# Compression-branch operand layout rebuilt for both K and V, and NSA probability scaling opened to two engines

A Trainium2 kernel in Tile, reviewed for correctness before it was run.

## The reference

~~~python
import math
import jax, jax.numpy as jnp
from jax import lax
import numpy as np
D_MODEL = 1024
BATCH = 1
SEQ = 512
DEPTH = 1
HEAD_DIM = 64
DIFF_HEADS = 8
DIFF_VDIM = 2 * HEAD_DIM
NSA_HEADS = 16
NSA_GROUPS = 4
NSA_HPG = NSA_HEADS // NSA_GROUPS
CMP_BLOCK = 32
CMP_STRIDE = 16
CMP_HIDDEN = 256
SEL_BLOCK = 64
SEL_TOP = 16
WINDOW = 512
FORCED_SCORE = 1e4
D_FF = 4 * D_MODEL
ROPE_THETA = 10000.0
EPS = 1e-6
Q_BLOCK = 128
DIFF_QK = DIFF_HEADS * 2 * HEAD_DIM
DIFF_V = DIFF_HEADS * DIFF_VDIM
NSA_Q = NSA_HEADS * HEAD_DIM
NSA_KV = NSA_GROUPS * HEAD_DIM
NSA_GATE = NSA_HEADS * 3
MERGE_GATE = 2 * D_MODEL
COLUMN_SPLITS = (DIFF_QK, DIFF_QK, DIFF_V, NSA_Q, NSA_KV, NSA_KV, NSA_KV, NSA_KV, NSA_KV, NSA_KV, NSA_GATE, MERGE_GATE)
D_IN = DIFF_QK * 2 + DIFF_V + NSA_Q + 6 * NSA_KV + NSA_GATE + MERGE_GATE
kernel_name = "hybrid_diffattn_nsa_gated_block"
def rmsnorm(x, g):
    xf = x.astype(jnp.float32)
    y = xf * lax.rsqrt(jnp.mean(xf * xf, axis=-1, keepdims=True) + EPS)
    return (y * g.astype(jnp.float32)).astype(x.dtype)
def rope(x, pos):
    half = x.shape[-1] // 2
    inv_freq = ROPE_THETA ** (-jnp.arange(half, dtype=jnp.float32) / half)
    ang = pos.astype(jnp.float32)[:, None] * inv_freq[None, :]
    bshape = (1, ang.shape[0]) + (1,) * (x.ndim - 3) + (half,)
    cos = jnp.cos(ang).reshape(bshape)
    sin = jnp.sin(ang).reshape(bshape)
    xf = x.astype(jnp.float32)
    x1, x2 = xf[..., :half], xf[..., half:]
    return jnp.concatenate([x1 * cos - x2 * sin, x2 * cos + x1 * sin], axis=-1).astype(x.dtype)
def masked_softmax(s, mask):
    s = jnp.where(mask, s.astype(jnp.float32), -jnp.inf)
    m = jnp.max(s, axis=-1, keepdims=True)
    m = jnp.where(jnp.isfinite(m), m, 0.0)
    e = jnp.where(mask, jnp.exp(s - m), 0.0)
    return e / jnp.maximum(jnp.sum(e, axis=-1, keepdims=True), 1e-30)
def diff_attention(q, k, v, lam, lambda_init, subln_g):
    B, S, H, _, Dh = q.shape
    scale = Dh ** -0.5
    kpos = jnp.arange(S)
    def block(i):
        q0 = i * Q_BLOCK
        qb = lax.dynamic_slice_in_dim(q, q0, Q_BLOCK, axis=1)
        s = jnp.einsum('bqhcd,bkhcd->bhcqk', qb, k).astype(jnp.float32) * scale
        qpos = q0 + jnp.arange(Q_BLOCK)
        causal = kpos[None, :] <= qpos[:, None]
        p = jax.nn.softmax(jnp.where(causal, s, -jnp.inf), axis=-1)
        a = p[:, :, 0] - lam * p[:, :, 1]
        return jnp.einsum('bhqk,bkhe->bqhe', a.astype(v.dtype), v)
    o = lax.map(block, jnp.arange(S // Q_BLOCK))
    o = o.transpose(1, 0, 2, 3, 4).reshape(B, S, H, -1)
    o = rmsnorm(o, subln_g) * (1.0 - lambda_init)
    return o.reshape(B, S, H * o.shape[-1])
def compress(kv, pos_emb, w1, w2):
    B, S, G, Dh = kv.shape
    n_cmp = (S - CMP_BLOCK) // CMP_STRIDE + 1
    idx = jnp.arange(n_cmp)[:, None] * CMP_STRIDE + jnp.arange(CMP_BLOCK)[None, :]
    blocks = kv[:, idx] + pos_emb[None, None, :, None, :]
    blocks = blocks.transpose(0, 1, 3, 2, 4).reshape(B, n_cmp, G, CMP_BLOCK * Dh)
    return jax.nn.gelu(blocks @ w1) @ w2
def nsa_attention(q, k_cmp, v_cmp, k_slc, v_slc, k_win, v_win, gates):
    B, S, Hq, Dh = q.shape
    G, Hg = NSA_GROUPS, NSA_HPG
    scale = Dh ** -0.5
    dt = v_slc.dtype
    n_cmp = k_cmp.shape[1]
    n_sel = S // SEL_BLOCK
    n_top = min(SEL_TOP, n_sel)
    cmp_start = jnp.arange(n_cmp) * CMP_STRIDE
    cmp_end = cmp_start + CMP_BLOCK - 1
    sel_start = jnp.arange(n_sel) * SEL_BLOCK
    sel_ids = jnp.arange(n_sel)
    overlap = ((cmp_start[:, None] < sel_start[None, :] + SEL_BLOCK)
               & (cmp_end[:, None] >= sel_start[None, :])).astype(jnp.float32)
    k_blk = k_slc.reshape(B, n_sel, SEL_BLOCK, G, Dh).transpose(0, 3, 1, 2, 4)
    v_blk = v_slc.reshape(B, n_sel, SEL_BLOCK, G, Dh).transpose(0, 3, 1, 2, 4)
    kw_pad = jnp.pad(k_win, ((0, 0), (WINDOW, 0), (0, 0), (0, 0)))
    vw_pad = jnp.pad(v_win, ((0, 0), (WINDOW, 0), (0, 0), (0, 0)))
    b_idx = jnp.arange(B)[:, None, None, None]
    g_idx = jnp.arange(G)[None, :, None, None]
    def block(i):
        q0 = i * Q_BLOCK
        qpos = q0 + jnp.arange(Q_BLOCK)
        qb = lax.dynamic_slice_in_dim(q, q0, Q_BLOCK, axis=1).reshape(B, Q_BLOCK, G, Hg, Dh)
        gb = lax.dynamic_slice_in_dim(gates, q0, Q_BLOCK, axis=1)
        s = jnp.einsum('bqghd,bngd->bghqn', qb, k_cmp) * scale
        p_cmp = masked_softmax(s, cmp_end[None, :] <= qpos[:, None])
        o_cmp = jnp.einsum('bghqn,bngd->bqghd', p_cmp.astype(dt), v_cmp)
        imp = jnp.einsum('bghqn,nj->bgqj', p_cmp, overlap)
        cur = qpos // SEL_BLOCK
        forced = (sel_ids[None, :] == 0) | (sel_ids[None, :] == cur[:, None]) | (sel_ids[None, :] == cur[:, None] - 1)
        imp = jnp.where(forced, FORCED_SCORE, imp)
        imp = jnp.where(sel_start[None, :] <= qpos[:, None], imp, -jnp.inf)
        top_val, top_idx = lax.top_k(imp, n_top)
        sel_ok = jnp.isfinite(top_val)
        ks = k_blk[b_idx, g_idx, top_idx]
        vs = v_blk[b_idx, g_idx, top_idx]
        s = jnp.einsum('bqghd,bgqnld->bghqnl', qb, ks) * scale
        tok_pos = top_idx[..., None] * SEL_BLOCK + jnp.arange(SEL_BLOCK)
        m = sel_ok[..., None] & (tok_pos <= qpos[None, None, :, None, None])
        p = masked_softmax(s.reshape(B, G, Hg, Q_BLOCK, n_top * SEL_BLOCK),
                           m.reshape(B, G, 1, Q_BLOCK, n_top * SEL_BLOCK))
        p = p.reshape(B, G, Hg, Q_BLOCK, n_top, SEL_BLOCK)
        o_slc = jnp.einsum('bghqnl,bgqnld->bqghd', p.astype(dt), vs)
        kw = lax.dynamic_slice_in_dim(kw_pad, q0, WINDOW + Q_BLOCK, axis=1)
        vw = lax.dynamic_slice_in_dim(vw_pad, q0, WINDOW + Q_BLOCK, axis=1)
        kwpos = q0 - WINDOW + jnp.arange(WINDOW + Q_BLOCK)
        dist = qpos[:, None] - kwpos[None, :]
        s = jnp.einsum('bqghd,bkgd->bghqk', qb, kw) * scale
        p = masked_softmax(s, (dist >= 0) & (dist < WINDOW) & (kwpos[None, :] >= 0))
        o_win = jnp.einsum('bghqk,bkgd->bqghd', p.astype(dt), vw)
        shp = (B, Q_BLOCK, Hq, Dh)
        return (gb[..., 0:1] * o_cmp.reshape(shp) + gb[..., 1:2] * o_slc.reshape(shp)
                + gb[..., 2:3] * o_win.reshape(shp))
    o = lax.map(block, jnp.arange(S // Q_BLOCK))
    return o.transpose(1, 0, 2, 3, 4).reshape(B, S, Hq * Dh)
def setup_inputs(seed: int = 0) -> dict:
    key = jax.random.key(seed)
    k = jax.random.split(key, 26)
    f32 = jnp.float32
    nrm = lambda kk, shape, sc: jax.random.normal(kk, shape, f32) * sc
    gain = lambda kk, shape: 1.0 + 0.02 * jax.random.normal(kk, shape, f32)
    L = DEPTH
    return {
        "x": jax.random.normal(k[0], (BATCH, SEQ, D_MODEL), f32),
        "ln_mix_g": gain(k[1], (L, D_MODEL)),
        "w_in": nrm(k[2], (L, D_MODEL, D_IN), D_MODEL ** -0.5),
        "diff_q_norm_g": gain(k[3], (L, HEAD_DIM)),
        "diff_k_norm_g": gain(k[4], (L, HEAD_DIM)),
        "diff_lambda_q1": nrm(k[5], (L, HEAD_DIM), 0.1),
        "diff_lambda_k1": nrm(k[6], (L, HEAD_DIM), 0.1),
        "diff_lambda_q2": nrm(k[7], (L, HEAD_DIM), 0.1),
        "diff_lambda_k2": nrm(k[8], (L, HEAD_DIM), 0.1),
        "diff_subln_g": gain(k[9], (L, DIFF_VDIM)),
        "nsa_q_norm_g": gain(k[10], (L, HEAD_DIM)),
        "nsa_k_norm_g": gain(k[11], (L, 3, HEAD_DIM)),
        "cmp_pos_k": nrm(k[12], (L, CMP_BLOCK, HEAD_DIM), 0.1),
        "cmp_pos_v": nrm(k[13], (L, CMP_BLOCK, HEAD_DIM), 0.1),
        "cmp_k_w1": nrm(k[14], (L, CMP_BLOCK * HEAD_DIM, CMP_HIDDEN), (CMP_BLOCK * HEAD_DIM) ** -0.5),
        "cmp_k_w2": nrm(k[15], (L, CMP_HIDDEN, HEAD_DIM), CMP_HIDDEN ** -0.5),
        "cmp_v_w1": nrm(k[16], (L, CMP_BLOCK * HEAD_DIM, CMP_HIDDEN), (CMP_BLOCK * HEAD_DIM) ** -0.5),
        "cmp_v_w2": nrm(k[17], (L, CMP_HIDDEN, HEAD_DIM), CMP_HIDDEN ** -0.5),
        "w_proj_diff": nrm(k[18], (L, DIFF_V, D_MODEL), DIFF_V ** -0.5),
        "w_proj_nsa": nrm(k[19], (L, NSA_Q, D_MODEL), NSA_Q ** -0.5),
        "w_out": nrm(k[20], (L, D_MODEL, D_MODEL), D_MODEL ** -0.5),
        "ln_mlp_g": gain(k[21], (L, D_MODEL)),
        "w_mlp_up": nrm(k[22], (L, D_MODEL, D_FF), D_MODEL ** -0.5),
        "w_mlp_down": nrm(k[23], (L, D_FF, D_MODEL), D_FF ** -0.5),
    }
def reference(x, ln_mix_g, w_in, diff_q_norm_g, diff_k_norm_g, diff_lambda_q1, diff_lambda_k1,
              diff_lambda_q2, diff_lambda_k2, diff_subln_g, nsa_q_norm_g, nsa_k_norm_g,
              cmp_pos_k, cmp_pos_v, cmp_k_w1, cmp_k_w2, cmp_v_w1, cmp_v_w2,
              w_proj_diff, w_proj_nsa, w_out, ln_mlp_g, w_mlp_up, w_mlp_down):
    B, S, D = x.shape
    G = NSA_GROUPS
    pos = jnp.arange(S)
    n_cmp = (S - CMP_BLOCK) // CMP_STRIDE + 1
    cmp_center = jnp.arange(n_cmp) * CMP_STRIDE + (CMP_BLOCK - 1) / 2.0
    split_at = [int(c) for c in np.cumsum(COLUMN_SPLITS)[:-1]]
    for l in range(DEPTH):
        h = rmsnorm(x, ln_mix_g[l])
        proj = h @ w_in[l]
        (dq, dk, dv, nq, kc, vc, ksl, vsl, kwn, vwn, ng, mg) = jnp.split(proj, split_at, axis=-1)
        dq = rope(rmsnorm(dq.reshape(B, S, DIFF_HEADS, 2, HEAD_DIM), diff_q_norm_g[l]), pos)
        dk = rope(rmsnorm(dk.reshape(B, S, DIFF_HEADS, 2, HEAD_DIM), diff_k_norm_g[l]), pos)
        dv = dv.reshape(B, S, DIFF_HEADS, DIFF_VDIM)
        lambda_init = 0.8 - 0.6 * math.exp(-0.3 * l)
        lam = (jnp.exp(jnp.sum(diff_lambda_q1[l].astype(jnp.float32) * diff_lambda_k1[l].astype(jnp.float32)))
               - jnp.exp(jnp.sum(diff_lambda_q2[l].astype(jnp.float32) * diff_lambda_k2[l].astype(jnp.float32)))
               + lambda_init)
        y_diff = diff_attention(dq, dk, dv, lam, lambda_init, diff_subln_g[l])
        nq = rope(rmsnorm(nq.reshape(B, S, NSA_HEADS, HEAD_DIM), nsa_q_norm_g[l]), pos)
        k_cmp = compress(kc.reshape(B, S, G, HEAD_DIM), cmp_pos_k[l], cmp_k_w1[l], cmp_k_w2[l])
        k_cmp = rope(rmsnorm(k_cmp, nsa_k_norm_g[l, 0]), cmp_center)
        v_cmp = compress(vc.reshape(B, S, G, HEAD_DIM), cmp_pos_v[l], cmp_v_w1[l], cmp_v_w2[l])
        k_slc = rope(rmsnorm(ksl.reshape(B, S, G, HEAD_DIM), nsa_k_norm_g[l, 1]), pos)
        k_win = rope(rmsnorm(kwn.reshape(B, S, G, HEAD_DIM), nsa_k_norm_g[l, 2]), pos)
        nsa_gates = jax.nn.sigmoid(ng).reshape(B, S, NSA_HEADS, 3)
        y_nsa = nsa_attention(nq, k_cmp, v_cmp, k_slc, vsl.reshape(B, S, G, HEAD_DIM), k_win,
                              vwn.reshape(B, S, G, HEAD_DIM), nsa_gates)
        merge = jax.nn.sigmoid(mg).reshape(B, S, 2, D)
        mixed = merge[:, :, 0] * (y_diff @ w_proj_diff[l]) + merge[:, :, 1] * (y_nsa @ w_proj_nsa[l])
        x = x + mixed @ w_out[l]
        h = rmsnorm(x, ln_mlp_g[l])
        x = x + jnp.square(jax.nn.relu(h @ w_mlp_up[l])) @ w_mlp_down[l]
    return x
_drawn_inputs = setup_inputs
def setup_inputs(seed=0):
    import zlib
    import numpy as np
    out = dict(_drawn_inputs(seed))
    spreads = {}
    factors = {'ln_mix_g': 3.234,
     'diff_q_norm_g': 5.21,
     'diff_k_norm_g': 6.545,
     'diff_lambda_q1': 200.0,
     'diff_lambda_k2': 3.39,
     'diff_subln_g': 16.127,
     'nsa_q_norm_g': 8.0,
     'nsa_k_norm_g': 8.0,
     'cmp_pos_k': 8.0,
     'cmp_pos_v': 16.173,
     'ln_mlp_g': 9.109}
    for name, (base, spread) in spreads.items():
        noise = np.random.default_rng([zlib.crc32(name.encode()), seed]).standard_normal(out[name].shape)
        drawn = base * np.exp(spread * noise) if base else spread * noise
        out[name] = __import__('jax').numpy.asarray(drawn.astype(out[name].dtype))
    for name, factor in factors.items():
        out[name] = (out[name] * factor).astype(out[name].dtype)
    return out
~~~

## The kernel before

This version passed the check below.

Parts that the change does not touch are left out, as marked.

~~~python
import heapq
import math
from contextlib import ExitStack
import numpy as np
import concourse.bass as bass
import concourse.tile as tile
from concourse import mybir
from concourse._compat import with_exitstack
F32 = mybir.dt.float32
F32R = mybir.dt.float32r
AF = mybir.ActivationFunctionType
OP = mybir.AluOpType
AX = mybir.AxisListType
S = 512
D = 1024
NT = S // 128
KT = D // 128
DFF = 4096
HD = 64
EPS = 1e-6
NEG = -1e30
S_LAT, P_LAT, T_LAT = 1000, 4000, 2000
SLACK = 250
PIECE = 1e-3
C_DQ, C_DK, C_DV, C_NQ = 0, 1024, 2048, 3072
C_KC, C_VC, C_KSL, C_VSL, C_KWN, C_VWN = 4096, 4352, 4608, 4864, 5120, 5376
C_NG, C_MG = 5632, 5680
T_ID, T_MASK, T_COS, T_SIN, T_CC, T_CS, T_CM, T_RV = 0, 128, 640, 768, 896, 928, 960, 1088
T_END = 1089
# ... lines 30 to 48 left out
class Pe:
    def __init__(self, sched):
        self.now, self.sched = 0.0, sched
    def run(self, tasks):
# ... lines 53 to 70 left out
class Engine:
    def __init__(self, sched, name, eng):
        self.sched, self.name, self.eng = sched, name, eng
    def __getattr__(self, method):
        fn = getattr(self.eng, method)
        return lambda *a, **k: self.sched.note([(self.name, method, fn)], a, k)
class Pool:
    def __init__(self, sched, pool, space):
        self.sched, self.pool, self.space = sched, pool, space
    def tile(self, shape, dtype, tag=None, bufs=1, name=None):
        if tag is None:
            t = self.pool.tile(shape, dtype, bufs=bufs, name=name)
        else:
            t = self.pool.tile(shape, dtype, tag=tag, bufs=bufs, name=name)
# ... lines 85 to 94 left out
class Sched:
    LAT = {("PE", "ACT"): 197, ("PE", "DVE"): 197, ("ACT", "DVE"): 141, ("ACT", "PE"): 366, ("DVE", "ACT"): 128,
# ... lines 97 to 105 left out
    OWN = {"ACT": 142, "DVE": 127, "POOL": 102}
# ... lines 107 to 142 left out
    TWICE = ("tensor_tensor", "tensor_scalar", "scalar_tensor_tensor", "tensor_copy")
    def ported(self, eng, method, aps, k):
# ... lines 145 to 148 left out
        return eng == "DVE" and method in self.TWICE and not any(
            self.tiles[x.tensor.name].space == bass.MemoryType.PSUM for x in aps if x.tensor.name in self.tiles)
    def note(self, ways, a, k):
        aps = [x for x in a if isinstance(x, bass.AP)] + [x for x in k.values() if isinstance(x, bass.AP)]
        op = Op()
# ... lines 154 to 213 left out
    def flush(self):
# ... lines 215 to 247 left out
        while len(done) < len(ops):
# ... lines 249 to 290 left out
            for b in op.bufs:
                b.left -= 1
                b.end = max(b.end, op.end)
                if b.left == 0 and b.group is not None:
                    self.held[b.group] -= 1
                    self.grant(b.group, b.end + 150)
        for op in sorted(done, key=lambda o: o.start):
            op.ways[op.eng][0](*op.a, **op.k)
            op.ways = op.a = op.k = op.users = op.deps = None
class When:
    def __init__(self, pe):
        self.pe, self.t = pe, None
    def after(self, ns):
        self.t = self.pe.now + ns
    def __call__(self):
        return self.t is not None and self.pe.now >= self.t
class Slots:
# ... lines 308 to 313 left out
    def take(self, k):
        assert self.free >= k
        self.free -= k
    def give(self, k):
        self.free += k
class WStream:
    def __init__(self, pool, split):
        self.pool, self.split = pool, split
        self.todo, self.raw, self.done, self.i = [], [], [], 0
    def add(self, load, lo_engs, width=1024):
        self.todo.append((load, lo_engs, width))
    def get(self):
        i = self.i
        self.i += 1
        for k in range(len(self.done), min(i + 2, len(self.todo))):
            self.fetch(k + 1)
            hi = self.pool.tile([128, 1024], F32R, tag="whi", bufs=2, name="whi")
            lo = self.pool.tile([128, 1024], F32R, tag="wlo", bufs=2, name="wlo")
            for c in (slice(0, 512), slice(512, self.todo[k][2])):
                self.split(hi[:, c], lo[:, c], self.raw[k][:, c], lo_engs=self.todo[k][1])
            self.raw[k] = None
            self.done.append((hi, lo))
            self.fetch(k + 2)
# ... lines 337 to 339 left out
    def fetch(self, n):
        for k in range(len(self.raw), min(n + 1, len(self.todo))):
            raw = self.pool.tile([128, 1024], F32, tag="raw", bufs=2, name="wraw")
            self.todo[k][0](raw)
            self.raw.append(raw)
@with_exitstack
def hybrid_block(ctx: ExitStack, tc: tile.TileContext, x, ln_mix_g, w_in, dqg, dkg, lq1, lk1, lq2, lk2,
                 subg, nqg, nkg, posk, posv, kw1, kw2, vw1, vw2, wpd, wpn, wout, ln_mlp_g, wup, wdown,
                 tab, out):
    nc = tc.nc
    sched = Sched(nc)
    V, A, P, T, Q = (Engine(sched, n, e) for n, e in (("DVE", nc.vector), ("ACT", nc.scalar), ("POOL", nc.gpsimd),
                                                      ("PE", nc.tensor), ("SP", nc.sync)))
    MT = bass.MemoryType
    ctx.enter_context(tc.manual_schedule())
    def pool(stack, name, space=bass.MemoryType.SB):
        kw = {} if space == bass.MemoryType.SB else {"space": getattr(MT, space)}
        return Pool(sched, stack.enter_context(tc.tile_pool(name=name, bufs=1, **kw)), space)
# ... lines 358 to 360 left out
    const = pool(ctx, "const")
    dram = pool(ctx, "dram", bass.MemoryType.DRAM)
    hpool = pool(ctx, "hpool")
    wp = pool(ctx, "wp")
    def f(ap):
        return ap.bitcast(F32)
    COPY = {"ACT": "copy", "DVE": "tensor_copy"}
    def copy(out, src, engs=("ACT", "DVE")):
        sched.note([(e, COPY[e], getattr(sched.engs[e], COPY[e])) for e in engs], (out, src), {})
    def tt(out, a, b, op, engs=("DVE",)):
        sched.note([(e, "tensor_tensor", sched.engs[e].tensor_tensor) for e in engs], (out, a, b), {"op": op})
    def split(hi, lo, src, hi_engs=("ACT", "DVE"), lo_engs=("DVE",)):
        copy(hi, src, hi_engs)
        tt(lo, src, f(hi), OP.subtract, lo_engs)
    pe = Pe(sched)
    def mm(out, lhsT, rhs, n, start, stop):
        T.matmul(out, lhsT=lhsT, rhs=rhs, start=start, stop=stop)
        pe.now += max(113.0, 5.5 + n * 0.4315)
    def tr(out, src):
        T.transpose(out, src, ident)
        pe.now += 113.0
    ws = WStream(wp, split)
    def rows(w, c0, n=512):
        def piece(kp):
            src = w[kp * 256:(kp + 1) * 256, c0:c0 + n].rearrange("(a p) n -> p a n", p=128)
            return lambda raw: Q.dma_start(raw.rearrange("p (a n) -> p a n", a=2), src)
        return piece
    def segs(w, c0, strides, n):
        def piece(kp):
            base = w[kp * 256:(kp + 1) * 256, c0:c0 + n].rearrange("(a p) n -> p a n", p=128)
            srcs = [bass.AP(tensor=base.tensor, offset=base.offset + a * base.ap[1][0] + o,
                            ap=[base.ap[0], list(strides[-1]), base.ap[2]])
                    for a in range(2) for o in outer]
            def load(raw):
                m = strides[-1][1] * n
                for k, src in enumerate(srcs):
                    Q.dma_start(raw[:, k * m:(k + 1) * m].rearrange("p (s n) -> p s n", n=n), src)
            return load
        outer = [0] if len(strides) == 1 else [k * strides[0][0] for k in range(strides[0][1])]
        return piece
    def gemm_tm(banks, xh, xl, nk=KT, mark=False, by_bank=0, n=512, per=2):
        def step(t, kt, hi, lo):
            c0 = kt % per * n
            wh, wl, o = hi[:, c0:c0 + n], lo[:, c0:c0 + n], banks[t][:, :n]
            mm(o, xh(t, kt), wh, n, kt == 0, False)
            mm(o, xh(t, kt), wl, n, False, False)
# ... lines 407 to 440 left out
    hTh = hpool.tile([128, NT, KT, 128], F32R, tag="hh", name="hTh")
    hTl = hpool.tile([128, NT, KT, 128], F32R, tag="hl", name="hTl")
    yd = [dram.tile([128, 2, 512], F32, name=f"yd{h}") for h in range(8)]
    yn = [dram.tile([128, 512], F32, name=f"yn{h}") for h in range(8)]
    t0d = [dram.tile([128, 512], F32, name=f"t0d{h}") for h in range(8)]
    t1d = [dram.tile([128, 512], F32, name=f"t1d{h}") for h in range(8)]
    m0d = [dram.tile([128, 512], F32, name=f"m0d{h}") for h in range(8)]
    hx = lambda t, kt: hTh[:, t, kt, :]
    lx = lambda t, kt: hTl[:, t, kt, :]
    hxs = lambda kt: (hTh[:, :, kt, :], hTl[:, :, kt, :])
    with ExitStack() as ps:
        pg = pool(ps, "pg", bass.MemoryType.PSUM)
# ... lines 453 to 456 left out
        def k_tile(dtype=F32R):
            return att.tile([128, 2, 2, 512], dtype, tag="kk", bufs=3, name="kk")
        xt2 = [k_tile(F32).rearrange("p a b n -> p a (b n)") for _ in range(2)]
        xts = [xt2[t // 2][:, t % 2] for t in range(NT)]
        gmix = k_tile(F32).rearrange("p a b n -> p (a b n)")[:, 0:D]
        UW = 2096
        hn4 = f(att.tile([128, 2 * UW], F32R, tag="big", bufs=1, name="hn4"))
        cst = const.tile([128, T_END], F32, name="cst")
# ... lines 465 to 471 left out
        mhalf = const.tile([128, 16], F32, name="mhalf")
        epsc = const.tile([128, 16], F32, name="epsc")
# ... lines 474 to 484 left out
        for piece in first_chunk:
            ws.add(piece, ("DVE", "POOL"))
        ws.fetch(0)
        Q.dma_start(xts[2], x2[256:384, :])
        Q.dma_start(xts[3], x2[384:512, :])
        ws.fetch(1)
        def alt_banks():
            return [pscore.tile([128, 512], F32, tag="s", name="ga"),
                    ptr.tile([128, 512], F32, tag="t", bufs=2, name="ga"),
                    ptr.tile([128, 512], F32, tag="t", bufs=2, name="ga"),
                    pav.tile([128, 512], F32, tag="av", name="ga")]
        turned = alt_banks() + alt_banks()
        mss = []
        for t in range(NT):
            ms = att.tile([128, 2], F32, tag="st2", bufs=4, name="ms")
            A.activation(hn4[:, t * D:(t + 1) * D], xts[t], AF.Square, scale=1.0 / 32.0, accum_out=ms[:, 0:1])
            rsqrt(ms[:, 1:2], ms[:, 0:1])
            mss.append(ms)
        for t in range(NT):
            hn = hn4[:, t * D:(t + 1) * D]
            for q in range(2):
# ... lines 506 to 508 left out
                for k in range(4):
                    kt = q * 4 + k
                    tr(pst[:, k * 128:(k + 1) * 128], hn[:, kt * 128:(kt + 1) * 128])
                split(hTh[:, t, q * 4:q * 4 + 4, :], hTl[:, t, q * 4:q * 4 + 4, :],
                      pst.rearrange("p (k n) -> p k n", k=4), hi_engs=("ACT",))
        Q.dma_start(cst[:, T_MASK:], tab[:, T_MASK:])
        small = const.tile([128, 6, 64], F32, name="small")
        lrow = att.tile([128, 6, 64], F32, tag="ev", bufs=4, name="lrow")
        for k, src in enumerate((dqg, dkg, nqg)):
            Q.dma_start(small[:, k, :], bcast_row(src[0]))
        Q.dma_start(small[:, 3:6, :], bcast_row(nkg[0]))
        for k, src in enumerate((lq1, lk1, lq2, lk2)):
            Q.dma_start(lrow[:, k, :], bcast_row(src[0]))
        sgain = const.tile([128, 1], F32, name="sgain")
        Q.dma_start(sgain, subg.rearrange("o p -> p o"))
        def rope_tab(tag, g, cs, sn):
            n = cs.shape[1]
            Ct = const.tile([128, n, 2, 32], F32, tag=tag + "c", name="ropec")
            St = const.tile([128, n, 2, 32], F32, tag=tag + "s", name="ropes")
# ... lines 528 to 541 left out
        lam = const.tile([128, 4], F32, name="lam")
# ... lines 543 to 555 left out
        def gbanks():
            return [pg.tile([128, 512], F32, tag="g", bufs=4, name="gb") for _ in range(4)]
        def mask_for(i):
            return cst[:, T_MASK + 384 - 128 * i:T_MASK + 512]
        gates = att.tile([128, NT, 48], F32, bufs=1, name="gates")
        kcT = att.tile([128, 4, 2, 32], F32R, bufs=1, name="kcT")
        vh = att.tile([128, 2, 64], F32R, bufs=1, name="vh")
        zz = att.tile([128, 64], F32, bufs=1, name="zz")
        V.memset(zz, 0.0)
        q_slots, k_slots, v_slots, r_slots = Slots(9), Slots(3), Slots(12), Slots(5)
        p_slots = [Slots(4)] + [Slots(2) for _ in range(NT - 1)]
        t_free, s_free = [0.0, 0.0], [0.0]
        def t_bank():
            return lambda: pe.now >= t_free[0]
        def t_use(ns):
            t_free.pop(0)
            t_free.append(pe.now + ns)
        vtiles, ready = {}, {}
        def there(key):
            if key not in ready:
                ready[key] = When(pe)
            return ready[key]
        U = [None, None]
        vcraw = [None]
        def u_split(kv, srcs):
            U[kv] = att.tile([128, 2, UW], F32R, tag="big", bufs=1, name="U")
            u = U[kv]
            pp = att.tile([128, 48], F32, tag="pp", bufs=1, name="pp")
            Q.dma_start(pp, (posk, posv)[kv])
            split(u[:, 0, 2048:], u[:, 1, 2048:], pp)
            for c in range(2):
                for g in range(2):
                    c0 = (c * 2 + g) * 512
                    split(u[0:64, 0, c0:c0 + 512], u[0:64, 1, c0:c0 + 512], srcs[c][g * 64:(g + 1) * 64])
            Q.dma_start(f(u[64:128, :, 0:2047]), f(u[0:64, :, 1:2048]))
            there(("U", kv)).after(9000)
        def kc_chunk():
            banks = gbanks()
            yield from gemm_dm(banks, hxs)
            u_split(0, banks[:2])
            yield k_slots.can(1)
            k_slots.take(1)
            vcraw[0] = k_tile(F32)[:, 0]
            for c in range(2):
                copy(vcraw[0][:, c, :], banks[2 + c])
        def hidden(kv):
            yield there(("U", kv))
            u = U[kv]
            w2r = att.tile([128, 2, 64], F32, tag="sc", bufs=2, name="w2r")
            Q.dma_start(w2r, (kw2, vw2)[kv][0].rearrange("(m p) n -> p m n", p=128))
            w2s = att.tile([128, 2, 2, 64], F32R, tag="pc", bufs=4, name="w2s")
            split(w2s[:, :, 0, :], w2s[:, :, 1, :], w2r)
            ghs = []
            for m in range(2):
                yield t_bank()
                hb = ptr.tile([128, 2, 256], F32, tag="t", bufs=2, name="hb")
                for a8 in range(2):
                    hi, lo = ws.get()
                    for aa in range(8):
                        a = a8 * 8 + aa
                        u2 = u[:, :, 2 * a:2 * a + 16 * 129 + 1:16]
                        c0 = aa * 128
                        mm(hb[:, :, 0:130], hi[:, c0:c0 + 128], u2, 260, a == 0, False)
                        mm(hb[:, 0, 0:130], lo[:, c0:c0 + 128], u2[:, 0, :], 130, False, a == 15)
                    if a8 == 1:
                        t_use(2000)
                    yield PIECE
                hs = att.tile([128, 130], F32, tag="sc", bufs=2, name="hs")
                copy(hs, hb[:, 0, 0:130])
                V.tensor_tensor(hs, hs, hb[:, 1, 0:130], op=OP.add)
                u_ = att.tile([128, 128], F32, tag="yt", bufs=2, name="hu")
                V.tensor_scalar(u_, hs[:, 0:128], hs[:, 128:129], None, op0=OP.add)
                t3 = att.tile([128, 128], F32, tag="ysq", bufs=2, name="t3")
                V.tensor_tensor(t3, u_, u_, op=OP.mult)
                V.tensor_tensor(t3, t3, u_, op=OP.mult)
                V.scalar_tensor_tensor(t3, t3, 0.044715, u_, op0=OP.mult, op1=OP.add)
                A.activation(t3, t3, AF.Tanh, scale=math.sqrt(2.0 / math.pi))
                V.tensor_scalar(t3, t3, 1.0, 0.5, op0=OP.add, op1=OP.mult)
                V.tensor_tensor(t3, t3, u_, op=OP.mult)
                gh = att.tile([128, 2, 128], F32R, tag="pc", bufs=4, name="gh")
                split(gh[:, 0, :], gh[:, 1, :], t3)
                ghs.append(gh)
            if kv == 0:
                u_split(1, [vcraw[0][:, c, :] for c in range(2)])
                k_slots.give(1)
            side.append(cmp_out(kv, ghs, w2s))
        def weave(main, sub):
            gens = [main, sub]
            while gens:
                for g in list(gens):
                    while True:
                        try:
                            y = next(g)
                        except StopIteration:
# ... lines 650 to 655 left out
        def cmp_out(kv, ghs, w2s):
            yield 8000
            yield t_bank()
            ob = ptr.tile([128, 512], F32, tag="t", bufs=2, name="ob")
# ... lines 660 to 664 left out
            o = att.tile([128, 2, 64], F32, tag="o", bufs=1, name="o")
            o0 = o[:, 0, :]
            copy(o0, ob[:, 0:64])
            V.tensor_tensor(o0, o0, ob[:, 64:128], op=OP.add)
            if kv == 1:
                split(vh[:, 0, :], vh[:, 1, :], o0)
                there("cmp").after(2000)
                return
            st = att.tile([128, 2], F32, tag="st2", bufs=4, name="st2")
            t1 = att.tile([128, 64], F32, tag="yt", bufs=2, name="ct1")
            t2 = att.tile([128, 64], F32, tag="ysq", bufs=2, name="ct2")
            A.activation(t1, o0, AF.Square, scale=0.125, accum_out=st[:, 0:1])
            rsqrt(st[:, 1:2], st[:, 0:1])
            Ct, St = tabs["kc"]
# ... lines 679 to 686 left out
            pt = ptr.tile([128, 512], F32, tag="t", bufs=2, name="ptk")
            tr(pt[:, 0:128], o.rearrange("p a n -> p (a n)"))
            t_use(1500)
            split(kcT[:, :, 0, :], kcT[:, :, 1, :], pt[:, 0:128].rearrange("p (g n) -> p g n", g=4))
        def norm_rope(raw, nv, kinds, i):
            st = att.tile([128, 2, 8], F32, tag="st", bufs=4, name="str")
            t1 = att.tile([128, 512], F32, tag="t1", bufs=2, name="t1r")
            n = nv * 64
            sq = att.tile([128, 512], F32, tag="t2", bufs=2, name="sqr")
            A.activation(sq[:, :n], raw[:, :n], AF.Square, scale=0.125)
            V.reduce_sum(st[:, 0, :nv], sq[:, :n].rearrange("p (v n) -> p v n", n=64), axis=AX.X)
            rsqrt(st[:, 1, :nv], st[:, 0, :nv])
            t2 = att.tile([128, 512], F32, tag="t2", bufs=2, name="t2r")
            for v0, cnt, (Ct, St) in kinds:
                sl = slice(v0 * 64, (v0 + cnt) * 64)
                r3 = raw[:, sl].rearrange("p (v n) -> p v n", n=64)
                tt(t1[:, sl].rearrange("p (v n) -> p v n", n=64), r3,
                   Ct[:, i].rearrange("p h n -> p (h n)")[:, None, :].to_broadcast([128, cnt, 64]), OP.mult,
                   ("DVE", "POOL"))
                for h in range(2):
                    o = t2[:, sl].rearrange("p (v h n) -> p v h n", h=2, n=32)[:, :, h, :]
                    r = raw[:, sl].rearrange("p (v h n) -> p v h n", h=2, n=32)[:, :, 1 - h, :]
                    tt(o, r, St[:, i, h:h + 1, :].to_broadcast([128, cnt, 32]), OP.mult, ("POOL", "DVE"))
            tt(t1[:, :n], t1[:, :n], t2[:, :n], OP.add, ("DVE", "POOL"))
            V.tensor_tensor(raw[:, :n].rearrange("p (v n) -> p v n", n=64),
                            t1[:, :n].rearrange("p (v n) -> p v n", n=64),
                            st[:, 1, :nv, None].to_broadcast([128, nv, 64]), op=OP.mult)
        def tpair(rts, c0):
            pt = ptr.tile([128, 512], F32, tag="t", bufs=2, name="ptp")
            for i in range(NT):
                tr(pt[:, i * 128:(i + 1) * 128], rts[i][:, c0:c0 + 128])
            return pt
        def q_stacks(pt):
            qa = att.tile([128, 512], F32R, tag="q", bufs=9, name="qa")
            qb = att.tile([128, 512], F32R, tag="q", bufs=9, name="qb")
            copy(qa[0:64], pt[0:64])
            copy(qb[64:128], pt[64:128])
            V.tensor_tensor(qa[64:128], pt[0:64], f(qa[0:64]), op=OP.subtract)
            V.tensor_tensor(qb[0:64], pt[64:128], f(qb[64:128]), op=OP.subtract)
            return qa, qb
        group_keys = {}
        def k_dups(pt, key):
            kp = att.tile([128, 2, 512], F32R, tag="kp", bufs=1, name="kp")
            split(kp[:, 0, :], kp[:, 1, :], pt)
            if key[0] == "dk":
                kk = k_tile()
                dst = [kk[:, s] for s in range(2)]
            else:
                if key[2] == 0:
                    for s in range(2):
                        group_keys[key[1], s] = k_tile()
                dst = [group_keys[key[1], s][:, key[2]] for s in range(2)]
            for s in range(2):
# ... lines 740 to 764 left out
        def evac(banks, tag, bufs, n=512):
            raws = []
            for b in banks:
                raw = att.tile([128, 512], F32, tag=tag, bufs=bufs, name=tag)
# ... lines 769 to 781 left out
        def dv_chunk(c, mark=False):
# ... lines 783 to 787 left out
            for t in range(NT):
                for hp in range(2):
                    vt = att.tile([128, 2, 2, 128], F32R, tag="v", bufs=12, name="vt")
# ... lines 791 to 799 left out
        def nsa_values(p, t, src):
            vt = att.tile([128, 2, 2, 2, 64], F32R, tag="v", bufs=12, name="vtn")
# ... lines 802 to 813 left out
        def v_chunk(p):
# ... lines 815 to 822 left out
            V.tensor_scalar(gates, gates, 1.0, None, op0=OP.add)
            V.reciprocal(gates, gates)
            g0 = gates[:, 0, :].rearrange("p (h b) -> p h b", b=3)[:, :, 0]
            V.tensor_scalar(g0, g0, rowvalid, None, op0=OP.mult)
        def kv_chunk(p):
# ... lines 828 to 837 left out
        def nq_chunk(p):
# ... lines 839 to 842 left out
            raws = evac(banks, "rw", 5)
            jobs.append((raws, 8, lambda: [(0, 8, tabs["nq"])], [(c * 128, "q", ("nq", p, c)) for c in range(4)]))
        def scores(q, kk, i):
            n = (i + 1) * 128
            sb = pscore.tile([128, 512], F32, tag="s", name="sb")
# ... lines 848 to 850 left out
        def softmax_num(sb, i, stat):
            n = (i + 1) * 128
            p = att.tile([128, n], F32, tag=f"p{i}", bufs=2 if i else 4, name="p")
            V.tensor_tensor_reduce(p[:, :n], sb[:, :n], mask_for(i), scale=-0.125, scalar=3.0e38,
                                   op0=OP.add, op1=OP.min, accum_out=stat[:, 0:1])
            A.activation(p[:, :n], p[:, :n], AF.Exp, scale=-1.0, bias=stat[:, 0:1], accum_out=stat[:, 1:2])
            return p
        probs, stats = {}, {}
        def s_bank():
            return lambda: pe.now >= s_free[0]
        def s_use(ns):
            s_free.pop(0)
            s_free.append(pe.now + ns)
        def score_stream():
            for h in range(8):
                yield there(("dk", h))
                yield there(("dq", h))
                kv, qv = ready["dk", h].tiles, ready["dq", h].tiles
                for i in reversed(range(NT)):
                    st = att.tile([128, 12], F32, tag="sm", bufs=8, name="sm")
# ... lines 871 to 874 left out
                    for z in range(2):
                        yield s_bank()
                        ps_.append(softmax_num(scores(qv[z], kv[z], i), i, st[:, 2 * z:2 * z + 2]))
                        s_use(S_LAT + n)
                        yield 0
# ... lines 880 to 882 left out
                    V.scalar_tensor_tensor(p0[:, :n], p1[:, :n], st[:, 8:9], p0[:, :n], op0=OP.mult, op1=OP.add)
                    p_slots[i].give(1)
                    probs["d", h, i] = p0
                    stats[h, i] = st
                    there(("pd", h, i)).after(P_LAT + 3 * n)
                q_slots.give(2)
                k_slots.give(1)
            for p in range(2):
                for b in range(2):
                    yield there(("nk", p, b))
                for c in range(4):
                    yield there(("nq", p, c))
                ks = [ready["nk", p, b].tiles for b in range(2)]
                qs = [q for c in range(4) for q in ready["nq", p, c].tiles]
                yield there("cmp")
                yield from cmp_probs(p, qs)
                for h in range(8):
                    head = p * 8 + h
                    for b, i in [(b, i) for b in range(2) for i in reversed(range(NT))]:
                        if (b, i) == (1, 0):
# ... lines 903 to 910 left out
                        else:
                            sb = pscore.tile([128, 512], F32, tag="s", name="sb0")
                            for z in range(2):
                                mm(sb[:, :256].rearrange("p (b n) -> p b n", b=2), qs[h][:, 0:128],
                                   group_keys[p, h // 4][:, :, z, 0:128], 256, z == 0, z == 1)
                        for b_ in bs:
                            st = att.tile([128, 12], F32, tag="sm", bufs=8, name="smn")
                            pr = softmax_num(sb[:, b_ * 128:] if i == 0 else sb, i, st[:, 0:2])
                            V.reciprocal(st[:, 3:4], st[:, 1:2])
                            V.tensor_scalar(pr[:, :n], pr[:, :n], st[:, 3:4],
                                            gates[:, i, head * 3 + 1 + b_:head * 3 + 2 + b_], op0=OP.mult, op1=OP.mult)
                            probs[head, b_, i] = pr
                            there(("pn", head, b_, i)).after(P_LAT + 2.5 * n)
                        s_use(S_LAT + n * len(bs))
                        yield 0
                    q_slots.give(1)
                    if h % 4 == 3:
                        k_slots.give(1)
        pcs = {}
        def cmp_probs(p, qs):
            for i in range(NT):
                yield s_bank()
                sb = pscore.tile([128, 8, 2, 32], F32, tag="s", name="sbc")
# ... lines 934 to 936 left out
                sc = att.tile([128, 8, 32], F32, tag="sc", bufs=2, name="sc")
                V.tensor_tensor(sc, sb[:, :, 0, :], cmask[:, i:i + 1, :].to_broadcast([128, 8, 32]), op=OP.add)
                V.tensor_tensor(sc, sc, sb[:, :, 1, :], op=OP.add)
                st = att.tile([128, 3, 8], F32, tag="st3", bufs=2, name="st3")
                V.reduce_max(st[:, 0, :], sc, axis=AX.X)
                V.tensor_tensor(sc, sc, st[:, 0, :, None].to_broadcast([128, 8, 32]), op=OP.subtract)
                A.activation(sc, sc, AF.Exp, scale=0.125)
                V.reduce_sum(st[:, 1, :], sc, axis=AX.X)
                V.tensor_scalar(st[:, 1, :], st[:, 1, :], 1e-30, None, op0=OP.max)
                V.reciprocal(st[:, 2, :], st[:, 1, :])
                gc = gates[:, i, :].rearrange("p (h b) -> p h b", b=3)[:, p * 8:(p + 1) * 8, 0]
                V.tensor_tensor(st[:, 2, :], st[:, 2, :], gc, op=OP.mult)
                pc = att.tile([128, 8, 32], F32, tag="pc", bufs=4, name="pc")
                V.tensor_tensor(pc, sc, st[:, 2, :, None].to_broadcast([128, 8, 32]), op=OP.mult)
                pcs[p, i] = pc
                yield 0
            there(("pc", p)).after(6000)
        big = [None]
        vvars = {}
        def big_part(k):
            if big[0] is None:
                big[0] = att.tile([128, 2 * UW], F32R, tag="big", bufs=1, name="big")
            return big[0][:, k * 1024:(k + 1) * 1024]
        def cmp_transposed(p, g):
            pt = ptr.tile([128, 512], F32, tag="t", bufs=2, name="ptc")
# ... lines 962 to 964 left out
            for z in range(2):
                own, other = slice(z * 64, z * 64 + 64), slice(64 - z * 64, 128 - z * 64)
                copy(ct[own, z], pt[own])
                V.tensor_tensor(ct[other, z], pt[own], f(ct[own, z]), op=OP.subtract)
            return ct
# ... lines 970 to 977 left out
        def split_t(pt, n):
            ah = att.tile([128, 512], F32R, tag="ah", bufs=2, name="ah")
            al = att.tile([128, 512], F32R, tag="al", bufs=2, name="al")
            split(ah[:, :n], al[:, :n], pt[:, :n])
            t_use(T_LAT + 2 * n)
            return ah, al
        def value_stream():
# ... lines 985 to 989 left out
            def diff_av(h, i, ah, al, ys):
                st = stats.pop((h, i))
                av = pav.tile([128, 512], F32, tag="av", name="av")
# ... lines 993 to 996 left out
                yt = att.tile([128, 128], F32, tag="yt", bufs=2, name="yt")
                copy(yt, av[:, 0:128])
                V.tensor_tensor(yt, yt, av[:, 128:256], op=OP.add)
                sq = att.tile([128, 128], F32, tag="ysq", bufs=2, name="ysq")
                V.tensor_scalar(st[:, 9:10], st[:, 5:6], 1.0 / math.sqrt(128.0), None, op0=OP.mult)
                A.activation(sq, yt, AF.Square, scale=st[:, 9:10], accum_out=st[:, 10:11])
                rsqrt(st[:, 11:12], st[:, 10:11])
                V.tensor_scalar(ys[:, i, :], yt, st[:, 5:6], st[:, 11:12], op0=OP.mult, op1=OP.mult)
            def diff_end(h, ys):
                pt = ptr.tile([128, 512], F32, tag="t", bufs=2, name="pty")
                for i in range(NT):
                    tr(pt[:, i * 128:(i + 1) * 128], ys[:, i, :])
                yo = att.tile([128, 2, 512], F32R, tag="yo", bufs=1, name="yo")
                A.activation(yo[:, 0, :], pt, AF.Copy, scale=sgain)
                V.scalar_tensor_tensor(yo[:, 1, :], pt, sgain, f(yo[:, 0, :]), op0=OP.mult, op1=OP.subtract)
                t_use(T_LAT + 1024)
# ... lines 1013 to 1022 left out
            for h in range(8):
                yield lambda h=h: (h // 2, NT - 1) in vtiles
                ys = att.tile([128, NT, 128], F32, tag="ys", bufs=2, name="ys")
                for i in reversed(range(NT)):
# ... lines 1027 to 1030 left out
                    pt = ptr.tile([128, 512], F32, tag="t", bufs=2, name="pta")
# ... lines 1032 to 1043 left out
                if h % 2 == 1:
                    v_slots.give(4)
            def nsa_av(av, lv, ph, pl, c0, n, first, last):
                mm(av[:, c0:c0 + n], lv, ph, n, first, False)
                mm(av[:, c0:c0 + n], lv, pl, n, False, last)
            def nsa_end(head, av):
                tmp = att.tile([64, 512], F32, tag="ys", bufs=2, name="yt2")
                copy(tmp, av[64:128, :])
                if head % 2 == 0:
                    vvars["yp"] = att.tile([128, 512], F32, tag="yp", bufs=1, name="yp")
# ... lines 1054 to 1061 left out
            for p in range(2):
# ... lines 1063 to 1066 left out
                for h in range(8):
# ... lines 1068 to 1075 left out
                    def start(h=h, head=head, ct=ct, vvar=vvar):
                        av = pav.tile([128, 512], F32, tag="av", name="avn")
# ... lines 1078 to 1080 left out
                    for b in range(2):
                        for j in reversed(range(NT)):
# ... lines 1083 to 1086 left out
                            pt = ptr.tile([128, 512], F32, tag="t", bufs=2, name="ptn")
# ... lines 1088 to 1098 left out
                            lv = vtiles["n", p, j][:, b, g].rearrange("p a n -> p (a n)")
                            def step(head=head, lv=lv, ph=ph, pl=pl, j=j, n=n, b=b):
                                av = vvars["av", head]
                                last = b == 1 and j == 0
# ... lines 1103 to 1112 left out
        def mg_chunk(k, c):
            banks = gbanks()
            yield from gemm_dm(banks, hxs)
            for j in range(4):
                t = att.tile([128, 512], F32, tag="ev", bufs=4, name="mgt")
                A.activation(t, banks[j], AF.Tanh, scale=0.5)
                Q.dma_start((t0d, t1d)[k][c * 4 + j], t)
            yield 0
        def y_stream(src):
            parts = [big_part(2 + k).rearrange("p (a n) -> p a n", a=2) for k in range(2)]
            got = []
# ... lines 1124 to 1129 left out
        def pd_chunk(c):
            banks = gbanks()
            t0s = [att.tile([128, 512], F32, tag="ev", bufs=4, name="t0t") for _ in range(4)]
# ... lines 1133 to 1153 left out
        def pn_gemm(c, banks):
# ... lines 1155 to 1157 left out
            def xs_(kt):
# ... lines 1159 to 1161 left out
                else:
                    y = att.tile([128, 512], F32, tag="rw", bufs=5, name="yr")
# ... lines 1164 to 1172 left out
        def pn_end(c, banks):
            for j in range(4):
                t, m = (att.tile([128, 512], F32, tag="ev", bufs=4, name="tm") for _ in range(2))
# ... lines 1176 to 1185 left out
        def pairs():
            while True:
# ... lines 1188 to 1191 left out
                for tag in ("kp", "yo"):
                    u = att.tile([128, 2, 512], F32R, tag=tag, bufs=1, name="u")
                    yield u[:, 0], u[:, 1]
                for tag, n in (("v", 12), ("q", 8)):
                    for _ in range(n // 2):
                        yield [att.tile([128, 512], F32R, tag=tag, bufs={"v": 12, "q": 9}[tag], name="u")
# ... lines 1198 to 1203 left out
        def row_tile(nm):
            return att.tile([128, 512], F32, tag="rw", bufs=5, name=nm)
        def out_mlp():
            h2h = hpool.tile([128, KT, NT, 128], F32R, tag="hh", name="h2h")
            h2l = hpool.tile([128, KT, NT, 128], F32R, tag="hl", name="h2l")
            ms = att.tile([128, NT, 4], F32, bufs=1, name="ms2")
# ... lines 1210 to 1215 left out
            xb = f(att.tile([128, 2 * UW], F32R, tag="big", bufs=1, name="x1"))
            xs = [xb[:, t * D:(t + 1) * D] for t in range(NT)]
            gm = [att.tile([128, 512], F32, tag="t1", bufs=2, name="gm") for _ in range(2)]
# ... lines 1219 to 1293 left out
        def add(gen, pieces):
# ... lines 1295 to 1297 left out
            plan.append(gen)
        def eight(src):
            return [src(kp) for kp in range(KT // 2)]
        def w1_pieces(w):
# ... lines 1302 to 1320 left out
        def columns(per, runs):
            n = sum(m for _, m in runs)
            def piece(k0):
                k1 = min(k0 + per, KT)
                def load(raw):
                    o = raw[:, :(k1 - k0) * n].rearrange("p (a n) -> p a n", n=n)
                    at = 0
# ... lines 1328 to 1359 left out
_INS = ["x", "ln_mix_g", "w_in", "diff_q_norm_g", "diff_k_norm_g", "diff_lambda_q1", "diff_lambda_k1",
# ... lines 1361 to 1363 left out
def kernel(**inputs):
# ... lines 1365 to 1368 left out
    for name in _INS:
# ... lines 1370 to 1376 left out
        args.append(nc.dram_tensor(f"in_{name}_dram", a.shape, mybir.dt.from_np(a.dtype), kind="ExternalInput").ap())
    t = shape_table()
    arrays["in_table_dram"] = t
    args.append(nc.dram_tensor("in_table_dram", t.shape, F32, kind="ExternalInput").ap())
    args.append(nc.dram_tensor("out_0_dram", (1, S, D), F32, kind="ExternalOutput").ap())
# ... lines 1382 to 1386 left out
~~~

## The change

The change builds the compress MLP's moving operand for keys and values together, in one "big" tile. Tokens are regrouped by position within a 16-token block, so each matmul reads 130 consecutive columns where it used to stride by 16. The SBUF-to-SBUF shift DMA and the parked copy of V are no longer needed. For the NSA heads, the reciprocal and the gate are multiplied into one per-row factor, so that the scheduler can put the row scaling on either VectorE or ScalarE.

~~~diff
--- before.py
+++ after.py
@@ -366,8 +366,12 @@
         return ap.bitcast(F32)
     COPY = {"ACT": "copy", "DVE": "tensor_copy"}
     def copy(out, src, engs=("ACT", "DVE")):
         sched.note([(e, COPY[e], getattr(sched.engs[e], COPY[e])) for e in engs], (out, src), {})
+    def scaled(out, src, factor):
+        sched.note([("DVE", "tensor_scalar", lambda o, x, c: nc.vector.tensor_scalar(o, x, c, None, op0=OP.mult)),
+                    ("ACT", "activation", lambda o, x, c: nc.scalar.activation(o, x, AF.Copy, scale=c))],
+                   (out, src, factor), {})
     def tt(out, a, b, op, engs=("DVE",)):
         sched.note([(e, "tensor_tensor", sched.engs[e].tensor_tensor) for e in engs], (out, a, b), {"op": op})
     def split(hi, lo, src, hi_engs=("ACT", "DVE"), lo_engs=("DVE",)):
         copy(hi, src, hi_engs)
@@ -574,34 +578,40 @@
         def there(key):
             if key not in ready:
                 ready[key] = When(pe)
             return ready[key]
-        U = [None, None]
-        vcraw = [None]
-        def u_split(kv, srcs):
-            U[kv] = att.tile([128, 2, UW], F32R, tag="big", bufs=1, name="U")
-            u = U[kv]
-            pp = att.tile([128, 48], F32, tag="pp", bufs=1, name="pp")
-            Q.dma_start(pp, (posk, posv)[kv])
-            split(u[:, 0, 2048:], u[:, 1, 2048:], pp)
-            for c in range(2):
+        U = [None]
+        UP = 130
+        def u_split(srcs):
+            ut = att.tile([128, 2, 2, 8 * UP + 4], F32R, tag="big", bufs=1, name="U")
+            U[0] = ut
+            V.memset(f(ut[:, :, :, 8 * UP:]), 0.0)
+            raw = k_tile(F32).rearrange("p a b n -> p (a b n)").rearrange("p (v h g m) -> p v h g m", v=2, h=8, g=4)
+            for k, src in enumerate(srcs):
+                kv, c = k // 2, k % 2
                 for g in range(2):
-                    c0 = (c * 2 + g) * 512
-                    split(u[0:64, 0, c0:c0 + 512], u[0:64, 1, c0:c0 + 512], srcs[c][g * 64:(g + 1) * 64])
-            Q.dma_start(f(u[64:128, :, 0:2047]), f(u[0:64, :, 1:2048]))
-            there(("U", kv)).after(9000)
+                    for z in range(2):
+                        sv = src[g * 64:(g + 1) * 64].rearrange("p (m h z) -> p z h m", h=8, z=2)[:, z]
+                        copy(raw[z * 64:(z + 1) * 64, kv, :, c * 2 + g, :], sv)
+            for kv in range(2):
+                u = [ut[:, kv, w, 0:8 * UP].rearrange("p (h n) -> p h n", n=UP) for w in range(2)]
+                pp = att.tile([128, 48], F32, tag="pp", bufs=1, name="pp")
+                Q.dma_start(pp, (posk, posv)[kv])
+                split(u[0][:, :, 128:], u[1][:, :, 128:], pp[:, 0:32:2].rearrange("p (z h) -> p h z", z=2))
+                rv = raw[:, kv].rearrange("p h g m -> p h (g m)")
+                for h in (0, 4):
+                    split(u[0][:, h:h + 4, 0:128], u[1][:, h:h + 4, 0:128], rv[:, h:h + 4])
+                there(("U", kv)).after(6000)
         def kc_chunk():
             banks = gbanks()
             yield from gemm_dm(banks, hxs)
-            u_split(0, banks[:2])
             yield k_slots.can(1)
             k_slots.take(1)
-            vcraw[0] = k_tile(F32)[:, 0]
-            for c in range(2):
-                copy(vcraw[0][:, c, :], banks[2 + c])
+            u_split(banks)
+            k_slots.give(1)
         def hidden(kv):
             yield there(("U", kv))
-            u = U[kv]
+            u = U[0][:, kv]
             w2r = att.tile([128, 2, 64], F32, tag="sc", bufs=2, name="w2r")
             Q.dma_start(w2r, (kw2, vw2)[kv][0].rearrange("(m p) n -> p m n", p=128))
             w2s = att.tile([128, 2, 2, 64], F32R, tag="pc", bufs=4, name="w2s")
             split(w2s[:, :, 0, :], w2s[:, :, 1, :], w2r)
@@ -612,9 +622,10 @@
                 for a8 in range(2):
                     hi, lo = ws.get()
                     for aa in range(8):
                         a = a8 * 8 + aa
-                        u2 = u[:, :, 2 * a:2 * a + 16 * 129 + 1:16]
+                        at = a % 8 * UP + a // 8
+                        u2 = u[:, :, at:at + 130]
                         c0 = aa * 128
                         mm(hb[:, :, 0:130], hi[:, c0:c0 + 128], u2, 260, a == 0, False)
                         mm(hb[:, 0, 0:130], lo[:, c0:c0 + 128], u2[:, 0, :], 130, False, a == 15)
                     if a8 == 1:
@@ -634,11 +645,8 @@
                 V.tensor_tensor(t3, t3, u_, op=OP.mult)
                 gh = att.tile([128, 2, 128], F32R, tag="pc", bufs=4, name="gh")
                 split(gh[:, 0, :], gh[:, 1, :], t3)
                 ghs.append(gh)
-            if kv == 0:
-                u_split(1, [vcraw[0][:, c, :] for c in range(2)])
-                k_slots.give(1)
             side.append(cmp_out(kv, ghs, w2s))
         def weave(main, sub):
             gens = [main, sub]
             while gens:
@@ -916,10 +924,11 @@
                         for b_ in bs:
                             st = att.tile([128, 12], F32, tag="sm", bufs=8, name="smn")
                             pr = softmax_num(sb[:, b_ * 128:] if i == 0 else sb, i, st[:, 0:2])
                             V.reciprocal(st[:, 3:4], st[:, 1:2])
-                            V.tensor_scalar(pr[:, :n], pr[:, :n], st[:, 3:4],
-                                            gates[:, i, head * 3 + 1 + b_:head * 3 + 2 + b_], op0=OP.mult, op1=OP.mult)
+                            tt(st[:, 4:5], st[:, 3:4], gates[:, i, head * 3 + 1 + b_:head * 3 + 2 + b_], OP.mult,
+                               ("DVE", "POOL"))
+                            scaled(pr[:, :n], pr[:, :n], st[:, 4:5])
                             probs[head, b_, i] = pr
                             there(("pn", head, b_, i)).after(P_LAT + 2.5 * n)
                         s_use(S_LAT + n * len(bs))
                         yield 0
~~~

## The check

The check is the build for the chip, then a run in the instruction-level simulator with its race detector on. The run must end, and the outputs must be finite and agree with the reference within bounds. The ways it can end:

A. it passes
B. a data race: two accesses to the same memory (SBUF, PSUM or DRAM) that nothing orders, a PSUM bank conflict among them
C. a semaphore race: a wait that different increments can meet, or an increment or clear that is not ordered with a wait and can change what the wait sees
D. deadlock or hang: instructions wait on each other for ever, whether the build finds the cycle, the simulator stops, or the run times out
E. NaN or inf turns up in an output or on the way
F. wrong values: finite, but they differ from the reference by more than the check allows
G. a read of memory that was never written or still holds another tile's data, or an access out of bounds
H. the build refuses the kernel: no space, an operand or instruction that the hardware rules do not allow, or a check of the builder such as low-precision accumulation
I. the chip stops the program with an error

## The review, before the run

**Layout of U (the riskiest arithmetic).** The old operand read column `2a+16n`, which is token 16n+2a on partitions 0–63 and 16n+2a+1 on 64–127.
- The new `raw` holds token 16m+2h+z at `[z*64+d, kv, h, group, m]`, from `"p (m h z) -> p z h m"`.
- `at = a % 8 * UP + a // 8` selects h = a%8 and shifts m by a//8. The token read is 16(n+a//8)+2(a%8)+z = 16n+2a+z, the same as before.
- For a ≥ 8, n = 31 of a group reads the next group's first column, and n = 127 reads a position column. The old stride did the same. There are only 31 real blocks, so these columns are not valid outputs.

**Position column.** Column n = 128 falls at h\*130+128 for a < 8 and h\*130+129 for a ≥ 8.
- `pp[:, 0:32:2]` viewed as `(z h) -> h z` puts a = z\*8+h there, which is old column 2a.
- The bias `hs[:, 128:129]` is therefore unchanged.

**Bounds and uninitialised reads.** The largest `at` is 7\*130+1 = 911, so the slice ends at 1041 of 1044.
- Column 1040 is covered by `V.memset(f(ut[:, :, :, 8 * UP:]), 0.0)`. Columns 0–1039 of the hi and lo planes are covered by the two four-row splits plus the position split.
- `raw` is 2\*8\*4\*32 = 2048 elements. The loops over k, g and z write every one of them on both partition halves.

**Space.** U needs 2\*2\*1044 = 4176 words against the 4192 that `hn4` takes under tag "big". `pp` is allocated twice with `bufs=1`; the second DMA waits for the first position split, which is already traced.

**Slots and order.** `kc_chunk` takes one k slot, and `u_split` records every write and read of `raw` before `k_slots.give(1)`. A later `k_tile` therefore only waits for recorded readers.
- The old code held the slot until `hidden(0)` ended, so the new one is strictly looser. The wait for the slot comes before evacuation, but banks 2 and 3 were already held across that wait.
- One U replaces two successive ones. Its last readers are the matmuls of `hidden(1)`, which come before the compressed probabilities and the later `big` tile.

**PSUM.** The z = 0 and z = 1 copies read the same bank and quadrants and may go to different engines. The Trainium skill's page "PSUM — Partial Sum Buffer" says that even two reads collide there. Tile serialises same-bank pairs within a tensor, so this is closed. The banks are released after the copies.

**Partition rules.** The copies move 64-row halves from start `g*64` to `z*64`, a shift the old splits also made. The DVE subtraction has both SBUF inputs starting at partition 0.

**Row scaling.** `st[:, 4:5]` is written by `tt` before `scaled` reads it, and all three access patterns are passed to `sched.note`, output first.
- The lambdas take exactly those three arguments. `AF.Copy` with a [128,1] scale already occurs with `sgain`.
- The POOL way touches only SBUF. p\*(r\*g) against (p\*r)\*g is a rounding difference.
- `note` is partly hidden. A branch on argument 2 of an "activation" would meet an access pattern instead of a function; nothing shown does this.

**Least trust.** This is the float32r operand: an odd start (`at` odd for a ≥ 8), and a tail written as F32 by `memset`, when the kernel elsewhere keeps an F32 zero tile `zz`.
- The Trainium skill's page "SBUF — State Buffer" asks only for element alignment, and the counts 130 and 260 stay even.
- An F32 write into an F32R operand already passed in the old DMA, `f(u[64:128, :, 0:2047])`. A builder rule that treats engine writes differently from DMA is the remaining way to fail.

Chances: A 0.72, B 0.04, C 0.01, D 0.04, E 0.01, F 0.04, G 0.03, H 0.10, I 0.01.

Forecast: A

## The result

The version passed the check. It also gave the right result on a Trainium2 chip.

## Why

The change rewrites an index map and a synchronisation pattern. Both hold, mainly because the new map reproduces the old operand in every column whose output is used. Column 129 differs for a = 8 to 14, and its output is discarded.

**The operand.**
- The old matmul read column `2*a + 16*n` of a tile whose upper 64 partitions were shifted by one token. That is token 16n+2a below and 16n+2a+1 above.
- The new `raw` is filled through `"p (m h z) -> p z h m"` at `raw[z * 64:(z + 1) * 64, kv, :, c * 2 + g, :]`. With `at = a % 8 * UP + a // 8`, the read is 16(n + a//8) + 2(a%8) + z, which is 16n+2a+z.
- Writing the input side of the pattern as `(m z h)` would have kept every shape legal and given finite wrong values. A row pitch of 128 instead of `UP = 130` would have left no room for the two position columns of each row.

**The position column.**
- `hs[:, 128:129]` is the bias. The operand column at n = 128 is `h*130 + 128 + a//8`.
- `pp[:, 0:32:2].rearrange("p (z h) -> p h z", z=2)` puts pp[2(8z+h)] there, and with z = a//8 this is pp[2a], as before.
- Reading the sixteen values as `(h z)` would have paired fourteen of the sixteen weight slices with another position's embedding; a = 0 and a = 15 would have kept theirs.

**The last column.**
- For a = 15, `at` is 911 and the slice ends at column 1040 inclusive, one past the eight rows of 130.
- `V.memset(f(ut[:, :, :, 8 * UP:]), 0.0)` writes it. Without that line the matmul would have read bytes that this tile never wrote, although output column 129 is never used.

**Coverage and lifetime.**
- The loops over k, g and z fill all 2048 words of `raw` on both halves.
- The hi and lo splits cover rows 0–3, rows 4–7 and the position columns, so columns 0–1039 are written in all four planes.
- All reads of `raw` are recorded inside `u_split`, before `k_slots.give(1)`. The next `k_tile` can therefore wait on known readers.
- U takes 4176 words against 4192 for `hn4` under the same "big" tag. One tile now serves both `hidden(0)` and `hidden(1)`, so the allocation that used to wait for the first tile's readers is gone.
- `there(("U", kv)).after(6000)` keeps `hidden(kv)` from being traced before `u_split` has recorded the writes, and its 6000 paces the order of issue. The data order comes from tile dependencies. A value too small would place the matmuls early in the issue order.

**Row scaling.**
- `tt(st[:, 4:5], st[:, 3:4], gates[...], OP.mult, ...)` is noted before `scaled(pr[:, :n], pr[:, :n], st[:, 4:5])`, and the factor goes to `note` as a positional access pattern. The recorder collects it with `[x for x in a if isinstance(x, bass.AP)]`.
- A factor captured in the lambda's closure instead would have been invisible to that list, and no dependency on the multiply would have entered this scheduler's order.
- (p·r)·g became p·(r·g), a rounding difference that the check tolerated.

**Not settled.** No run with a part left out is shown. Which engine the scheduler chose for each `scaled` or `copy` is not visible, so it is unknown whether every permitted engine was exercised. How `note` treats an "activation" whose third argument is an access pattern lies in lines left out. The passing run shows only that what was emitted works.

## On a chip

A simulator pass alone does not show that the chip accepts the odd column starts of the float32r operand or stays free of timing-dependent hangs; the Trainium skill's page "VectorE: DVE Perf Modes" describes a hang tied to two SBUF inputs that start in different quadrants. The code shows the new subtraction starting both inputs at partition 0, where the old V split paired partition 64 of `vcraw` with partition 0 of `u`. Here the chip run gave the right result, which settles the odd starts for this build and its schedule; one right run does not rule out a hang that depends on timing.

## The review in hindsight

The forecast was right. The deciding step was the index calculation, "The token read is 16(n+a//8)+2(a%8)+z = 16n+2a+z, the same as before", together with the bound "the slice ends at 1041 of 1044" tied to the memset.

There are two real flaws. "A shift the old splits also made" covers only half of the copies. The old splits moved rows 64–127 down to 0–63, while the move from 0–63 up to 64–127 was done by the DMA `f(u[64:128, :, 0:2047])`. The new engine copies with g = 0 and z = 1 move upward, and the precedent for that, on VectorE, is `V.tensor_tensor(qa[64:128], pt[0:64], f(qa[0:64]), op=OP.subtract)`.

The PSUM point was closed by a framework rule although the kernel enters `tc.manual_schedule()`. No line was quoted to show that the rule applies there. The result agrees with the conclusion, though which engines ran the copies is not visible.

The suspicion placed on the F32 `memset` into the float32r operand did not come true in this build; the result says nothing of other F32 engine writes there.

## What to carry to other kernels

When a strided operand is regrouped into a dense one, write both index formulas out in the original coordinate and compare them, including the extra columns that ride along such as a bias or a boundary column. Then take the largest start plus the count and find the line that writes the last column read, even if its result is discarded. When a recorded call gains a wrapper, check that every tensor it reads is still among the arguments that the recorder inspects.
